# A change to a kernel

A Trainium2 kernel in raw Bass. Each change is traced through the code before it is run; then its result is given, and at the end why.

## The inputs

From the reference program:

~~~python
D_MODEL = 1024
BATCH = 1
SEQ = 256
DEPTH = 2
DEC_BATCH = 8
DEC_SEQ = 1
PAST_LEN = 1024
PAGE_SIZE = 128
BRANCH_W = D_MODEL // 2
HEAD_DIM = 64
ROPE_THETA = 500000.0
EPS = 1e-6
NEG = -1e30
FORCE = 1e9
Q_BLOCK = 128
HG_HEADS = 4
HG_K = BRANCH_W // HG_HEADS
HG_V = BRANCH_W // HG_HEADS
HG_CHUNK = 64
DSA_HEADS = BRANCH_W // HEAD_DIM
DSA_KV_HEADS = 2
IDX_HEADS = 8
IDX_DIM = 64
DSA_TOPK = 256
NSA_HEADS = BRANCH_W // HEAD_DIM
NSA_KV_HEADS = 2
CMP_BLOCK = 32
CMP_STRIDE = 16
CMP_HIDDEN = HEAD_DIM
SEL_BLOCK = 64
SEL_TOPN = 16
WINDOW = 512
DSA_KV_W = DSA_KV_HEADS * HEAD_DIM
NSA_KV_W = NSA_KV_HEADS * HEAD_DIM
IN_SPLITS = (
    HG_HEADS * HG_K, HG_HEADS * HG_K, HG_HEADS * HG_V, BRANCH_W,
    DSA_HEADS * HEAD_DIM, DSA_KV_W, DSA_KV_W, IDX_HEADS * IDX_DIM, IDX_DIM, IDX_HEADS, BRANCH_W,
    NSA_HEADS * HEAD_DIM, NSA_KV_W, NSA_KV_W, NSA_KV_W, NSA_KV_W, NSA_KV_W, NSA_KV_W, NSA_HEADS * 3, BRANCH_W,
    D_MODEL, D_MODEL, D_MODEL,
)
def setup_inputs(seed: int = 0) -> dict:
    key = jax.random.key(seed)
    ks = jax.random.split(key, 20)
    nrm = lambda k, shape, scale: scale * jax.random.normal(k, shape, jnp.float32)
    n_pages = PAST_LEN // PAGE_SIZE
    n_used = DEC_BATCH * n_pages
    n_phys = n_used + (n_used + 3) // 4
    page_table = jax.random.permutation(ks[2], n_phys)[:n_used].reshape(DEC_BATCH, n_pages).astype(jnp.int32)
    wc = min(WINDOW, PAST_LEN)
    return {
        'x_prompt': nrm(ks[0], (BATCH, SEQ, D_MODEL), 1.0),
        'x_sample': nrm(ks[1], (DEC_BATCH, DEC_SEQ, D_MODEL), 1.0),
        'cache_kv': nrm(ks[3], (DEPTH, n_phys, PAGE_SIZE, CACHE_W), 1.0),
        'page_table': page_table,
        'state_win': nrm(ks[4], (DEPTH, DEC_BATCH, wc, WIN_W), 1.0),
        'state_hgrn': nrm(ks[5], (DEPTH, DEC_BATCH, HG_HEADS, HG_K, HG_V), 0.3),
        'norm_g': 1.0 + nrm(ks[6], (DEPTH, D_MODEL), 0.02),
        'w_in': nrm(ks[7], (DEPTH, D_MODEL, IN_COLS), D_MODEL ** -0.5),
        'hgrn_lb_logits': nrm(ks[8], (DEPTH, HG_HEADS * HG_K), 0.5),
        'hgrn_onorm_g': 1.0 + nrm(ks[9], (DEPTH, HG_HEADS * HG_V), 0.02),
        'dsa_qk_norm_g': 1.0 + nrm(ks[10], (DEPTH, 2, HEAD_DIM), 0.02),
        'dsa_idx_k_norm_g': 1.0 + nrm(ks[11], (DEPTH, IDX_DIM), 0.02),
        'nsa_qk_norm_g': 1.0 + nrm(ks[12], (DEPTH, 4, HEAD_DIM), 0.02),
        'nsa_cmp_pe': nrm(ks[13], (DEPTH, 2, CMP_BLOCK, HEAD_DIM), 0.1),
        'nsa_cmp_w1': nrm(ks[14], (DEPTH, 2, CMP_BLOCK * HEAD_DIM, CMP_HIDDEN), (CMP_BLOCK * HEAD_DIM) ** -0.5),
        'nsa_cmp_b1': nrm(ks[15], (DEPTH, 2, CMP_HIDDEN), 0.01),
        'nsa_cmp_w2': nrm(ks[16], (DEPTH, 2, CMP_HIDDEN, HEAD_DIM), CMP_HIDDEN ** -0.5),
        'w_branch': nrm(ks[17], (DEPTH, 3, BRANCH_W, D_MODEL), BRANCH_W ** -0.5),
        'w_out': nrm(ks[18], (DEPTH, D_MODEL, D_MODEL), D_MODEL ** -0.5),
    }
def setup_inputs(seed=0):
    import zlib
    import numpy as np
    out = dict(_drawn_inputs(seed))
    spreads = {}
    factors = {'hgrn_onorm_g': 5.776,
     'dsa_qk_norm_g': 7.088,
     'dsa_idx_k_norm_g': 6.094,
     'nsa_qk_norm_g': 4.405,
     'nsa_cmp_pe': 5.228,
     'nsa_cmp_b1': 43.758}
    for name, (base, spread) in spreads.items():
        noise = np.random.default_rng([zlib.crc32(name.encode()), seed]).standard_normal(out[name].shape)
        drawn = base * np.exp(spread * noise) if base else spread * noise
        out[name] = jnp.asarray(drawn.astype(out[name].dtype))
    for name, factor in factors.items():
        out[name] = (out[name] * factor).astype(out[name].dtype)
    return out
~~~

## The kernel

This version passes the check below. Parts that the changes do not touch are left out, as marked.

~~~python
import numpy as np
import concourse.bass as bass
from concourse import mybir
from contextlib import ExitStack
F32 = mybir.dt.float32
I32 = mybir.dt.int32
ALU = mybir.AluOpType
ACT = mybir.ActivationFunctionType
AXX = mybir.AxisListType.X
D = 1024
LP = 256
NS = 8
# ... lines 13 to 18 left out
HD = 64
NH = 8
# ... lines 21 to 32 left out
ROWS = NS * NH
# ... lines 34 to 43 left out
Z_IQ, Z_DQ, Z_NQ, Z_IK, Z_DK, Z_NCK, Z_NSK, Z_NWK, Z_NCV, Z_IW, Z_NWV, Z_DV, Z_NSV, Z_HQ = (
    0, 4, 8, 12, 13, 14, 15, 16, 17, 18, 19, 20, 21, 24)
NZ = 28
# ... lines 47 to 88 left out
SLAB_FROM, NSLAB = {}, 0
# ... lines 90 to 99 left out
for _n in FRONT + BACK + GATES:
    if _n in SLAB_OF and _n not in SEVEN:
        for _j, _job in enumerate(SLAB_OF[_n][2]):
# ... lines 103 to 123 left out
def constants():
# ... lines 125 to 153 left out
    c["seq_rows"][:] = p[:, None] % 32 == np.arange(ROWS)[None, :] // NH
    c["own_32"][:] = p[:, None] % 32 == np.arange(NS)[None, :]
    c["own_s"][:] = p[:, None] % ROWS // NH == np.arange(NS)[None, :]
# ... lines 157 to 165 left out
def slab_layout(name, w_in, w_branch, w_out):
    if name in SLAB_OF:
        cols = []
        for g, (col, width) in enumerate(SLAB_OF[name][1]):
# ... lines 170 to 233 left out
def branch_gate_rows():
    m = np.zeros((4, 32, 3, 4, 128), np.float32)
    for h in range(NH):
# ... lines 237 to 239 left out
def hybrid_step(nc, x_cols, pages_kv, page_table, state_win, win_k, win_v, state_hgrn, weights, small_w, cmp_w1,
                const, gate_rows, y_cols, z_keys, z_vals, p_hgrn, s_win, s_hgrn):
    ctx = ExitStack()
    with ctx:
# ... lines 244 to 254 left out
        QF = sb("QF", [128, 3, 64])
        QC = sb("QC", [128, 2, NS * (ROWS + NH)])
# ... lines 257 to 281 left out
        arena = sb("arena", [128, ARENA])
        def at(off, *shape, rows=128):
            n = int(np.prod(shape))
            assert off + n <= ARENA, (off, shape)
            v = arena[0:rows, off:off + n]
            if len(shape) == 2:
                v = v.rearrange("p (a b) -> p a b", a=shape[0])
            if len(shape) == 3:
                v = v.rearrange("p (a b c) -> p a b c", a=shape[0], b=shape[1])
            if len(shape) == 4:
                v = v.rearrange("p (a b c d) -> p a b c d", a=shape[0], b=shape[1], c=shape[2])
            return v
        Z = at(0, NZ, LT)
        vrow = at(7392, 3, 384)
        HVs, HK, od, dqk, FQ = at(11680, 128), at(11808, 128), at(11936, 128), at(12064, NS), at(12192, 4, ROWS)
        VD = at(18208, NS, 128)
        HSQ = at(26528, 4 * LT)
        HO = at(25472, 4, LT)
        HV = at(10656, 2, BW)
        RL = at(12192, 2, 384)
        acc = at(12960, 384)
        msk = at(13728, 384)
        QI = at(13344, 4 * 80)
# ... lines 305 to 313 stand in the diff
        S = at(14112, NS, 4, 128)
        E_ = at(18208, 4, LP)
        D_ = at(19232, 4, LP)
        M_ = at(20256, 2, 1024)
        cb = at(22304, 4, LP)
        kT = at(23360, 4, LT)
        fT = at(24416, 4, LT)
        AT = at(25472, 3, 4, 128)
        SX = (at(18208, 2, 512), at(19232, 2, 1024))
        PT = (at(21280, 2, 512), at(16128, 2, 1024))
        OC = at(22816, 3, 4, LP)
        SC = at(25888, 2, NH, NCP)
# ... lines 326 to 331 left out
        PTC = at(20480, NH, LP)
# ... lines 333 to 354 left out
        in_w1 = w1_flat[:, NS * (ROWS + NH):NS * (ROWS + NH) + 5 * LT]
# ... lines 356 to 379 left out
        class Steps:
# ... lines 381 to 384 left out
            def __call__(self, r, step):
                return r * self.n + (self.steps.index(step) + 1 + self.lead * self.n)
            def before(self, r, step):
                assert self.lead
                return r * self.n + (self.steps.index(step) + 1)
            def mark(self, step):
                assert self.steps[self.done % len(self.steps)] == step, (step, self.steps, self.done)
# ... lines 392 to 409 left out
        proj_ready, proj_free = sem("proj_ready"), sem("proj_free")
# ... lines 411 to 415 left out
        grp_a = Steps("grp_a", ["sq k", "rs k", "sq dq", "rs dq", "sq nq", "rs nq"])
        grp_p = Steps("grp_p", ["ss k", "ss dq", "ss nq"])
        grp_v = Steps("grp_v", ["zr iq", "zr k", "zr dq", "zr nq"])
        N7 = range(len(SEVEN))
        sv_p = Steps("sv_p", [f"{b} {i}" for i in N7 for b in "abc"])
        sv_v = Steps("sv_v", ["T", "S 0", "S 1"] + sum([[f"a {i}", f"b {i}", f"c {i}"] + [f"S {i + 2}"] * (i < 4) + ["S 6"] * (i == 5) for i in N7], []))
        rows_p = Steps("rows_p", ["rows"])
        rows_a = Steps("rows_a", ["rows"])
        pidx_p = Steps("pidx_p", ["iw"] + [f"dot {h}" for h in range(NH)])
        pidx_a = Steps("pidx_a", ["iw"] + [f"relu {h}" for h in range(NH)])
        pidx_v = Steps("pidx_v", [f"acc {h}" for h in range(NH)] + ["mask"])
        sidx_v = Steps("sidx_v", ["qf", "iwd", "iws", "new", "flat", "left out"])
# ... lines 428 to 462 left out
        halves = (slice(0, HD), slice(HD, 128))
        HEADS = (0, 4, 1, 5, 2, 6, 3, 7)
        eight = [slice(32 * h, 32 * h + NS) for h in range(4)]
        all4 = slice(0, 96 + NS)
        quarter = [slice(32 * h, 32 * h + 32) for h in range(4)]
        seq_cols = slice(LP, LT)
        ranked = slice(TOPK_P, LT)
        attn = [(0, Z_DQ, Z_DK), (1, Z_NQ, Z_NSK), (2, Z_NQ, Z_NWK)]
# ... lines 471 to 475 left out
        def stationary(name, job, k):
            return slab_view(name)[:, k, job[2]:job[2] + job[3]]
# ... lines 478 to 484 left out
        def outputs_of(i):
            z0, z1 = ((fT if job[0] == "F" else Z)[:, job[1], :] for job in SLAB_OF[SEVEN[i]][2])
            return z0[:, 0:HT], z0[:, HT:LT], z1[:, 0:HT], z1[:, HT:LT]
        def slab_sources(name, l):
            n = SLAB_COLS[name]
            src = weights[l, SLAB_FROM[name]:SLAB_FROM[name] + 128 * n].rearrange("(p c) -> p c", p=128)
# ... lines 491 to 493 left out
            return [(dst[:, i:j], src[:, i:j]) for i, j in zip(cuts, cuts[1:])]
        def queries_of(a, s):
            o = s * (ROWS + NH) - s % NPAIR * NH
            return QC[:, a, o:o + 32]
# ... lines 498 to 503 left out
        def load_index_keys(engine, l, pair, pages):
            for i in range(NPG):
                for h in range(2):
                    if (2 * pair + h, i) in pages:
                        engine.dma_start(ikT[halves[h], pair, i * PAGE:(i + 1) * PAGE], page_of("index", l, pages[2 * pair + h, i]))\
# ... lines 509 to 529 left out
        def _(sp):
# ... lines 531 to 533 left out
            for l in range(DEPTH):
                l1 = bass.ds(l, 1)
                def send(name):
# ... lines 537 to 550 left out
                    for i, (dst, src) in enumerate(slab_sources(name, l)):
                        if name == "iq0":
                            sp.dma_start(dst, src).then_inc(iq_in[i], 16)
                            if l == 0 and i < 3:
                                x_columns(i + 1)
                        elif name == "iq1":
                            sp.dma_start(dst, src).then_inc(iq1_in[i], 16)
                        else:
                            sp.dma_start(dst, src).then_inc(slab_in[slot], 16)
# ... lines 560 to 640 left out
        def _(pool):
# ... lines 642 to 646 left out
            for l in range(DEPTH):
# ... lines 648 to 654 left out
                pool.dma_start(z_keys[l], Z[:, Z_IK:Z_IW, :]).then_inc(rows_out, 16)
                pool.dma_start(z_vals[l], Z[:, Z_NWV:Z_NSV + 1, :]).then_inc(rows_out, 16)
# ... lines 657 to 665 left out
                for u, h2 in enumerate(halves):
                    for kv, z in enumerate((Z_NCK, Z_NCV)):
                        for g, h in enumerate(halves):
                            nc.gpsimd.tensor_copy(XP[h2, kv, :, 18 * g:18 * g + NPB],
                                                  Z[h, z, 0:LP].rearrange("p (n t u) -> p t n u", t=ST, u=2)[:, :, :, u])
                            nc.gpsimd.tensor_copy(XP[h2, kv, :, 18 * g + NPB:18 * g + 18],
                                                  peT[h2, kv, :].rearrange("p (k t u) -> p t k u", t=ST, u=2)[:, :, :, u])
# ... lines 673 to 708 left out
        def is_T(job):
            return job[0] not in "VS"
        @block.tensor
        def _(pe):
# ... lines 713 to 723 left out
            for l in range(DEPTH):
                def project(name, only=None):
# ... lines 726 to 730 left out
                    for j, job in enumerate(jobs):
# ... lines 732 to 734 left out
                        if n < 4:
                            if l:
                                pe.wait_ge(nx_v.sem, nx_v(l - 1, f"x {4 + n}"))
                            for k in range(KD):
# ... lines 739 to 742 left out
                                last = mm(ps[:, n, ranked], stationary(name, job, k), XG[:, k, ranked], start=(k == 0), stop=(k == KD - 1))
# ... lines 744 to 747 left out
                        pe.wait_ge(proj_free, l * NJOB + (n + 1))
                        if is_T(job):
                            for k in range(KD):
                                if n == 4:
                                    pe.wait_ge(norm_v.sem, norm_v(l, f"hT {k}"))
                                last = mm(ps[0:job[3], n % 2, 0:LT], v[:, k, job[2]:job[2] + job[3]], hT[:, k, :], start=(k == 0), stop=(k == KD - 1))
                            last.then_inc(proj_ready, 1)
                        elif job[0] == "S":
                            heads = [slab_view(f"hi{i // 2}")[:, :, 128 * (i % 2):128 * (i % 2) + 128] for i in range(4)]
                            for k in range(KD):
                                for i in range(4):
                                    last = mm(ps[eight[i], n % 2, 0:128], hT[:, k, seq_cols], heads[i][:, k, :], start=(k == 0), stop=(k == KD - 1))
                            last.then_inc(proj_ready, 1)
                        else:
                            o, width = job[2], job[3]
# ... lines 763 to 771 left out
                def seven(i):
# ... lines 773 to 780 left out
                    elif i == 1:
                        pe.wait_ge(proj_free, l * NJOB + JOB_AT["dkv", 1] + 1 + 2)
# ... lines 783 to 799 left out
                    elif i == 6:
                        pe.wait_ge(proj_free, l * NJOB + JOB_AT["nq1", 1] + 1 + 2)
                    product(c[:, 0], a22, TS7[:, 3]).then_inc(sv_p.sem, sv_p.mark(f"c {i}"))
                def first_pair():
                    for k in range(KD):
# ... lines 805 to 807 left out
                        for n, job in enumerate(SLAB_OF["iq0"][2]):
                            if l and k == 0:
                                pe.wait_ge(nx_v.sem, nx_v(l - 1, f"x {4 + n}"))
                            last = mm(ps[:, n, ranked], stationary("iq0", job, k), XG[:, k, ranked], start=(k == 0), stop=(k == KD - 1))
                            if k == KD - 1:
                                last.then_inc(proj_ready, 1)
                def group(step):
                    name = step[3:]
# ... lines 816 to 838 left out
                seven(6)
                group("ss nq")
                project("hf1", 0)
                pe.wait_ge(sv_v.sem, sv_v(l, "c 6"))
                project("hf1", 1)
                project("hq0", 0)
                pe.wait_ge(grp_a.sem, grp_a(l, "rs nq"))
                for t in range(3):
                    n = 128 if t < 2 else NS
                    cols = slice(t * 128, t * 128 + n)
                    for i, z in enumerate((Z_DV, Z_NSV, Z_NWV)):
                        last = nc.tensor.transpose(ps[0:n, 2 + t, 128 * i:128 * i + 128], Z[:, z, cols], ident)
# ... lines 851 to 857 stand in the diff
                def dots(n):
                    if n >= 2:
                        pe.wait_ge(pidx_a.sem, pidx_a(l, f"relu {n - 2}"))
                    h = HEADS[n]
                    r, j, bank = halves[h // 4], h % 4, 4 + n % 2
                    mm(ps[:, bank, 0:128], Z[r, Z_IQ + j, 0:128], Z[r, Z_IK, 0:128], start=True, stop=True)
                    mm(ps[:, bank, 128:384], Z[r, Z_IQ + j, 128:256], Z[r, Z_IK, 0:256], start=True, stop=True)\
                        .then_inc(pidx_p.sem, pidx_p.mark(f"dot {n}"))
                def key_scores(pair):
                    for i in range(2):
                        pe.wait_ge(ik_in[pair][i], (l + 1) * NPG * 16)
                    for i, h2 in enumerate(halves):
                        last = mm(ps[h2, 6, :], QI[:, pair * ROWS:(pair + 1) * ROWS], ikT[:, pair, i * 512:i * 512 + 512],
# ... lines 871 to 875 left out
                iwd = iwD.rearrange("p s h -> p (s h)")
                mm(ps[0:NS, 3, 0:64], ones[0:NS, 0:NS], iwd, start=True, stop=True)
                mm(ps[0:NS, 3, 64:128], Z[0:HD, Z_IK, seq_cols], QF[0:HD, 0, :], start=True, stop=True)
                for h2 in halves:
                    last = mm(ps[h2, 6, 0:NS], iwd, ones[0:NS, 0:NS], start=True, stop=True)
# ... lines 881 to 894 left out
                Zq = Z[:, Z_HQ:Z_HQ + 4, :]
                pe.wait_ge(hg_v.sem, hg_v(l, "f"))
                for t in range(2):
                    for h in range(4):
                        last = mm(ps[:, 2 + t, h * 128:h * 128 + 128], kT[:, h, t * 128:t * 128 + 128], Zq[:, h, t * 128:t * 128 + 128], start=True, stop=True)
# ... lines 900 to 902 left out
                def level_blocks(i):
                    if i < 5:
                        return [(h, h) for h in halves]
                    if i == 5:
                        return [(slice(r, r + 32), slice(r + 32, r + 64)) for r in (0, 64)]
                    return [(halves[0], halves[1])]
# ... lines 909 to 945 left out
                for q in range(4):
                    h2 = halves[q // 2]
                    last = mm(ps[eight[q], 7, 0:NQ], iwS[h2], RI[h2, (q % 2) * NQ:(q % 2) * NQ + NQ], start=True, stop=True)
# ... lines 949 to 956 left out
                pe.wait_ge(proj_free, l * NJOB + JOB_AT["hi1", 0] + 4)
                for h in range(4):
                    c = slice(h * 128, h * 128 + 128)
# ... lines 960 to 970 left out
                for h in range(4):
                    last = mm(ps[eight[h], 5, 0:128], kT[:, h, seq_cols], ident, start=True, stop=True)
# ... lines 973 to 976 left out
                for h in range(4):
                    c = slice(h * 128, h * 128 + 128)
# ... lines 979 to 981 left out
                for h in range(4):
                    last = mm(ps[eight[h], 2, 0:NS], Zq[:, h, seq_cols], kT[:, h, seq_cols], start=True, stop=True)
# ... lines 984 to 1009 left out
                def scores(a, t):
                    _, zq, zk = attn[a]
                    for j in range(4):
                        for g, r in enumerate(halves):
                            q = Z[r, zq + j, t * 128:t * 128 + 128]
                            if t == 0:
                                last = mm(ps[:, g, j * 128:j * 128 + 128], q, Z[r, zk, 0:128], start=True, stop=True)
                            else:
                                last = mm(ps[:, 2 + 2 * g + j // 2, (j % 2) * 256:(j % 2) * 256 + 256], q, Z[r, zk, 0:256], start=True, stop=True)
# ... lines 1019 to 1022 left out
                pe.wait_ge(proj_free, l * NJOB + NJOB + 2)
# ... lines 1024 to 1029 left out
                for a in range(3):
# ... lines 1031 to 1040 left out
                    for t in range(2):
# ... lines 1042 to 1047 left out
                        for kb in range(t + 1):
                            for g, r in enumerate(halves):
# ... lines 1050 to 1074 left out
                for t in range(2):
                    for h in (0, 4, 1, 5, 2, 6, 3, 7):
                        r, j = halves[h // 4], h % 4
                        last = mm(ps[:, 4 + 2 * (h // 4) + t, j * NCP:j * NCP + NCP], Z[r, Z_NQ + j, t * 128:t * 128 + 128], ckP[r, 0:NCP], start=True, stop=True)
# ... lines 1079 to 1084 left out
                for t in range(2):
                    for h in range(NH):
# ... lines 1087 to 1090 left out
                for t in range(2):
                    for g, r in enumerate(halves):
# ... lines 1093 to 1098 left out
                for c in range(3):
                    if c:
                        pe.wait_ge(cp_v.sem, cp_v(l, f"gb {c - 1}"))
                    for j in range(4):
                        r = slice(32 * j, 32 * j + 24)
# ... lines 1104 to 1113 left out
                def page_scores(u):
                    p, hf = u // 2, u % 2
                    for a, o in enumerate((K_DSA, K_SEL)):
# ... lines 1117 to 1158 left out
                for a, (h, c) in enumerate(((halves[0], 0), (halves[1], 0), (halves[0], NS))):
# ... lines 1160 to 1178 left out
                mm(ps[halves[1], 3, 0:NSEL], PTc[0:NCS, :], K("cover", NCS), start=True, stop=True).then_inc(dc_p.sem, dc_p.mark("imp"))
                for b in range(NS):
                    mm(ps[eight[b % 4], 7, b // 4 * 128:b // 4 * 128 + 128], PTc[0:NCS, b * NH:(b + 1) * NH], CV[0:NCS, b, :], start=True, stop=True)
                pe.wait_ge(dc_v.sem, dc_v(l, "imp"))
                mm(ps[halves[1], 3, 0:NSEL], K("group_sum")[halves[1], :], dr[halves[1], 0:NSEL], start=True, stop=True)\
# ... lines 1184 to 1196 left out
                for a in range(3):
                    for b in range(NS):
                        mm(ps[eight[b % 4], 4 * (b // 4) + a, 0:128], pn8[:, a * ROWS + b * NH:a * ROWS + (b + 1) * NH], vn[:, a, :],
# ... lines 1200 to 1202 left out
                for k in (1, 0):
                    for i in range(NPG):
                        for a in range(2):
                            for q in range(4):
                                b = 4 * k + q
                                mm(ps[eight[q], 4 * k + a, 0:128], PTd[:, 2 * i + a, b * NH:(b + 1) * NH], V[:, b, i, a, :],
                                   start=False, stop=i == NPG - 1)
                    for i in range(4):
                        for q in range(4):
                            b = 4 * k + q
                            last = mm(ps[eight[q], 4 * k + 2, 0:128], PTd[:, 2 * NPG + i, b * NH:(b + 1) * NH], Vw[:, b, i, :], start=False, stop=i == 3)
# ... lines 1214 to 1216 left out
                for k in range(2):
                    for a in range(4):
                        last = nc.tensor.transpose(ps[:, 6 + k, a * 128:a * 128 + 96 + NH], so[all4, k, a * 128:a * 128 + 128], ident[all4, all4])
# ... lines 1220 to 1247 left out
        IW_SCALE = NH ** -0.5 * HD ** -0.5
        taken = float(np.float32(TAKEN))
        @block.scalar
        def _(act):
            A = nc.scalar.activation
            def copy(out, in_, scale=1.0):
                return A(out, in_, ACT.Copy, scale=scale)
            def silu_gates(a):
                y = Y[:, a].rearrange("p a j t -> p (a j t)")
                A(y, y, ACT.Silu)
            act.sem_inc(proj_free, 2)
            small_loads(nc.scalar, 0)
            act.wait_ge(init_done, 2)
            for l in range(DEPTH):
                A(spare[:, :], epsb[:, :], ACT.Ln)
                for k in range(KD):
# ... lines 1264 to 1267 left out
                    A(SQX[:, k, :], xT[:, k, :], ACT.Square).then_inc(norm_a.sem, norm_a.mark(f"sq {k}"))
                act.wait_ge(norm_p.sem, norm_p(l, "sum"))
                A(rstd, ps[:, 7, 0:LT], ACT.Ln, scale=1.0 / D, bias=epsb[:, :])
                act.drain()
                A(rstd, rstd, ACT.Exp, scale=-0.5).then_inc(norm_a.sem, norm_a.mark("rstd"))
                act.sem_inc(proj_free, 4)
                if l == 0:
                    act.wait_ge(lb_v, 1)
                    A(lbl[:, 0:DEPTH, :], lbl[:, 0:DEPTH, :], ACT.Exp).then_inc(lb_a, 1)
                def evacuate(name, only=None):
                    for j, job in enumerate(SLAB_OF[name][2]):
                        if only not in (None, j):
                            continue
                        n = JOB_AT[name, j]
# ... lines 1282 to 1289 stand in the diff
                                last = copy(HVs[eight[i], :], ps[eight[i], n % 2, 0:128])
                            last.then_inc(proj_free, 1)
                            continue
                        if name == "ikw":
                            b, i, _ = SQUARES[Z_IK]
                            for h in halves:
                                copy(Z[h, Z_IK, :], ps[0:HD, n % 2, 0:LT])
                                A(SQ[b][h, i, :], ps[0:HD, n % 2, 0:LT], ACT.Square)
                            copy(Z[0:56, Z_IW, :], ps[HD:120, n % 2, 0:LT]).then_inc(proj_free, 1)
                            continue
                        if job[0] == "Y":
                            copy(Y[:, job[1] // 4, job[1] % 4, :], src).then_inc(proj_free, 1)
                            continue
                        if job[1] in SQUARES and job[0] == "T":
                            b, i, group = SQUARES[job[1]]
                            copy(Z[:, job[1], :], src)
                            A(SQ[b][:, i, :], src, ACT.Square).then_inc(proj_free, 1)
                            if job[1] == (Z_NWK if group == "k" else GROUPS[group][0] + 3):
                                act.drain().then_inc(grp_a.sem, grp_a.mark(f"sq {group}"))
                            continue
                        if job[0] == "T":
                            A(Z[0:job[3], job[1], :], src, ACT.Silu if name[:2] == "hq" else ACT.Copy).then_inc(proj_free, 1)
                            continue
                        w, o = job[3], job[4]
                        copy(HV[:, :, o:o + w], ps[:, n % 2, :].rearrange("p (t c) -> p t c", t=2)[:, :, 0:w]).then_inc(proj_free, 1)
                def squares(i):
                    act.wait_ge(sv_v.sem, sv_v(l, f"c {i}"))
                    for job in SLAB_OF[SEVEN[i]][2]:
                        if job[1] in SQUARES:
                            b, c, group = SQUARES[job[1]]
                            A(SQ[b][:, c, :], Z[:, job[1], :], ACT.Square)
                            if job[1] == (Z_NWK if group == "k" else GROUPS[group][0] + 3):
                                act.drain().then_inc(grp_a.sem, grp_a.mark(f"sq {group}"))
                def roots(name):
                    n = GROUPS[name][1]
                    act.wait_ge(grp_p.sem, grp_p(l, f"ss {name}"))
                    act.wait_ge(grp_v.sem, grp_v(l, f"zr {BEFORE[name]}"))
                    A(T1[:, 0:n, :], ps[:, 2:2 + n, 0:LT], ACT.Ln, bias=epsb[:, :])
                    act.drain()
                    A(T1[:, 0:n, :], T1[:, 0:n, :], ACT.Exp, scale=-0.5).then_inc(grp_a.sem, grp_a.mark(f"rs {name}"))
                for name in FRONT[2:]:
                    if name in SEVEN:
                        squares(SEVEN.index(name))
                    elif name in SLAB_OF:
# ... lines 1334 to 1346 stand in the diff
                    copy(vrow[0:n, t, :], ps[0:n, 2 + t, 0:384])
                act.drain().then_inc(rows_a.sem, rows_a.mark("rows"))
                evacuate("hq0", 1)
                act.wait_ge(pidx_p.sem, pidx_p(l, "iw"))
                copy(iwP, ps[:, 2, 0:2 * NH].rearrange("p (t h) -> p t h", t=2), IW_SCALE).then_inc(pidx_a.sem, pidx_a.mark("iw"))
                act.wait_ge(sidx_p.sem, sidx_p(l, "iwb"))
                copy(iwB[0:NS, :], ps[0:NS, 3, 0:64], IW_SCALE)
                A(i2, ps[0:NS, 3, 64:128], ACT.Relu)
                act.drain().then_inc(sidx_a.sem, sidx_a.mark("new"))
                def relus(n):
                    act.wait_ge(pidx_p.sem, pidx_p(l, f"dot {n}"))
                    if n >= 2:
                        act.wait_ge(pidx_v.sem, pidx_v(l, f"acc {n - 2}"))
                    A(RL[:, n % 2, :], ps[:, 4 + n % 2, 0:384], ACT.Relu).then_inc(pidx_a.sem, pidx_a.mark(f"relu {n}"))
                relus(0)
                relus(1)
                evacuate("hq1", 0)
                for n in range(2, 6):
                    relus(n)
                evacuate("hq1", 1)
# ... lines 1367 to 1370 left out
                A(D_, fT[:, :, 0:LP], ACT.Ln).then_inc(hg_a.sem, hg_a.mark("ln"))
                evacuate("hi0")
                DE = (E_, D_)
                for i in range(2):
                    act.wait_ge(hg_v.sem, hg_v(l, f"d {i}"))
                    A(DE[i], DE[i], ACT.Exp).then_inc(hg_a.sem, hg_a.mark(f"e {i}"))
                evacuate("hi1", 0)
                act.wait_ge(skey_p.sem, skey_p(l, "dot 3"))
                A(RI, ps[:, 6, :], ACT.Relu).then_inc(sidx_a.sem, sidx_a.mark("relu"))
                evacuate("hi1", 1)
                gates = iter(GATE_JOBS)
                mixes = iter(range(NMIX))
                def take(bank, func=ACT.Copy):
# ... lines 1384 to 1387 left out
                    A(mix_at[n], ps[:, bank, 0:LT], func).then_inc(mx_a.sem, mx_a.mark(f"m {n}"))
                for i in range(2, 9):
                    act.wait_ge(hg_v.sem, hg_v(l, f"d {i}"))
                    A(DE[i % 2], DE[i % 2], ACT.Exp).then_inc(hg_a.sem, hg_a.mark(f"e {i}"))
                    evacuate(*next(gates))
                act.wait_ge(hg_p.sem, hg_p(l, "a 7"))
                copy(AT[:, 2, :, :], ps[:, 6, :].rearrange("p (h t) -> p h t", h=4)).then_inc(hg_a.sem, hg_a.mark("far"))
                evacuate(*next(gates))
                act.wait_ge(hg_p.sem, hg_p(l, "o"))
                for t in range(2):
                    last = copy(HO[:, :, t * 128:t * 128 + 128], ps[:, 6 + t, :].rearrange("p (h t) -> p h t", h=4))
                last.then_inc(hg_a.sem, hg_a.mark("o"))
                evacuate(*next(gates))
                act.wait_ge(hg_p.sem, hg_p(l, "kfT"))
                copy(M_[:, 1, :].rearrange("p (b c) -> p b c", b=2), ps[:, 2:4, :]).then_inc(hg_a.sem, hg_a.mark("kfT"))
                act.wait_ge(hg_p.sem, hg_p(l, "kd"))
                copy(HK[all4], ps[all4, 5, 0:128]).then_inc(hg_a.sem, hg_a.mark("kd"))
                evacuate(*next(gates))
                act.wait_ge(hg_p.sem, hg_p(l, "sfin"))
                copy(cb[:, :, 0:128], ps[:, 4, :].rearrange("p (h v) -> p h v", h=4)).then_inc(hg_a.sem, hg_a.mark("sfin"))
                evacuate(*next(gates))
                act.drain()
                silu_gates(slice(0, 2))
                act.wait_ge(hg_p.sem, hg_p(l, "od"))
                copy(od[all4], ps[all4, 5, 128:256]).then_inc(hg_a.sem, hg_a.mark("od"))
                act.wait_ge(hg_p.sem, hg_p(l, "odT"))
                copy(HO[:, :, seq_cols], ps[:, 4, 0:128].rearrange("p (h s) -> p h s", h=4)[:, :, 0:NS]).then_inc(hg_a.sem, hg_a.mark("odT"))
                act.drain()
                A(HSQ, HO.rearrange("p h t -> p (h t)"), ACT.Square).then_inc(hg_a.sem, hg_a.mark("sq"))
                A(spare[:, :], epsb[:, :], ACT.Ln)
# ... lines 1418 to 1420 left out
                A(hsq[:, 0:2, :], ps[:, 4:6, 0:352], ACT.Ln, scale=1.0 / 128, bias=epsb[:, :])
                A(hsq[:, 2, :], ps[:, 0, 0:352], ACT.Ln, scale=1.0 / 128, bias=epsb[:, :]).then_inc(hg_a.sem, hg_a.mark("ln ss"))
                act.drain()
                A(HSQ, HSQ, ACT.Exp, scale=-0.5).then_inc(hg_a.sem, hg_a.mark("rs"))
                evacuate(*next(gates))
                def exps(a):
                    for t, g in GH:
# ... lines 1428 to 1430 left out
                        for j in range(4):
                            A(x[:, j, :], x[:, j, :], ACT.Exp, scale=-1.0, bias=st[:, c + j:c + j + 1], accum_out=sa[:, c + j:c + j + 1])
# ... lines 1433 to 1438 left out
                for a in range(3):
                    for t, g in GH:
# ... lines 1441 to 1448 left out
                        copy(PT[t][:, g, :].rearrange("p (b c) -> p b c", b=n), ps[:, b:b + n, :]).then_inc(at_a.sem, at_a.mark(f"pt {a}{t}{g}"))
# ... lines 1450 to 1452 left out
                copy(hB[0:HD], ps[HD:128, 0:2, 1:18])
                copy(hB[HD:128], ps[0:HD, 0:2, 18:35]).then_inc(cp_a.sem, cp_a.mark("hb"))
                silu_gates(slice(2, 3))
                act.wait_ge(cp_v.sem, cp_v(l, "sum"))
                for kv in range(2):
                    last = A(hidP[:, kv, 0:NCP], hS[:, kv, 0:NCP], ACT.Silu, bias=hbias[:, kv:kv + 1])
# ... lines 1459 to 1461 left out
                copy(ckP[:, 0:NCP], ps[:, 4, 0:NCP])
                copy(cvP[0:NCP, :], ps[0:NCP, 5, 0:128]).then_inc(cp_a.sem, cp_a.mark("out"))
# ... lines 1464 to 1466 left out
                A(SC, SC, ACT.Exp).then_inc(cp_a.sem, cp_a.mark("e"))
                for q in range(4):
                    last = A(nbs[32 * q:32 * q + 24, :], Z[32:56, Z_IW, :], ACT.Exp, scale=-1.0)
# ... lines 1470 to 1473 left out
                copy(PTC[0:NCP].rearrange("p h t -> p (h t)").rearrange("p (b c) -> p b c", b=4), ps[0:NCP, 0:4, :]).then_inc(cp_a.sem, cp_a.mark("t"))
                take(7)
                act.wait_ge(cp_p.sem, cp_p(l, "o"))
                for g in (1, 0):
                    r, b = halves[g], 5 + 2 * g
                    copy(OC[r, 0, :, 128:256], ps[r, b, :].rearrange("p (j t) -> p j t", j=4)).then_inc(cp_a.sem, cp_a.mark(f"ev {b}"))
# ... lines 1480 to 1483 left out
                def shift(p):
                    act.wait_ge(pg_p.sem, pg_p(l, f"u {2 * p + 1}"))
                    lo, hi = halves
                    copy(hb[lo], pair_blocks(p, hi)[:, :, 1:, 0])
                    copy(hb[hi], pair_blocks(p, lo)[:, :, 0:NCS, 1]).then_inc(dc_a.sem, dc_a.mark(f"hb {p}"))
                def hidden(p):
                    act.wait_ge(dc_v.sem, dc_v(l, f"sum {p}"))
                    x = hs.rearrange("p (e v) n -> p v e n", e=2)
                    for kv in range(2):
                        last = A(hid[:, kv], x[:, kv], ACT.Silu, bias=hbias[:, kv:kv + 1])
                    last.then_inc(dc_a.sem, dc_a.mark(f"hid {p}"))
                def take_compressed(p):
                    act.wait_ge(dc_p.sem, dc_p(l, f"w {p}"))
                    copy(ckd.rearrange("p (e q) n -> p q e n", e=2)[:, p], ps[:, 6 + p % 2, 0:2 * NCS].rearrange("p (e n) -> p e n", e=2))
                    copy(CV[0:NCS].rearrange("p (e q) n -> p q e n", e=2)[:, p], ps[0:NCS, 6 + p % 2, 128:384].rearrange("p (e n) -> p e n", e=2))\
# ... lines 1499 to 1505 left out
                copy(SS[:, 0:PAST].rearrange("p (b c) -> p b c", b=2), ps[:, 0:2, :], SCALE)
                for th in range(2):
                    copy(SW[0:ROWS, 256 * th:256 * th + 256], ps[halves[th], 2, 0:256], SCALE)
# ... lines 1509 to 1513 left out
                A(sc4[0:ROWS, 0:NCS], sc4[0:ROWS, 0:NCS], ACT.Exp, bias=st[0:ROWS, 40:41], accum_out=sa[0:ROWS, 40:41])
                act.drain().then_inc(dc_a.sem, dc_a.mark("e cmp"))
                A(SW[0:ROWS, 0:WIN + 1], SW[0:ROWS, 0:WIN + 1], ACT.Exp, bias=st[0:ROWS, 44:45], accum_out=sa[0:ROWS, 44:45])
# ... lines 1517 to 1519 left out
                copy(PTc[0:NCS, :], ps[0:NCS, 4, 0:ROWS]).then_inc(dc_a.sem, dc_a.mark("t cmp"))
                take(6)
                act.wait_ge(dc_v.sem, dc_v(l, "masked"))
                A(SS[:, 0:PAST + 1], SS[:, 0:PAST + 1], ACT.Exp, bias=st[:, 43:44], accum_out=sa[:, 43:44])
# ... lines 1524 to 1526 left out
                for i in range(2):
                    copy(PTd[:, 8 * i:8 * i + 8, :].rearrange("p i r -> p (i r)"), ps[:, 2 + 4 * i, :])
                copy(PTd[:, 16:20, :].rearrange("p i r -> p (i r)"), ps[:, 4, 0:256])
                copy(pn8, ps[0:NS, 4, 256:448])
                act.drain().then_inc(dc_a.sem, dc_a.mark("PT"))
                take(3)
                take(3, ACT.Sigmoid)
                act.drain()
                for a in range(3):
                    if a == 0:
                        act.wait_ge(back_in, l * 16 + 16)
                    for x in sig[a]:
                        last = A(x, x, ACT.Sigmoid)
                    last.then_inc(ga_a.sem, ga_a.mark(f"sg {a}"))
                take(3, ACT.Sigmoid)
        @block.vector
        def _(ve):
            TT, TS, STT, TC = nc.vector.tensor_tensor, nc.vector.tensor_scalar, nc.vector.scalar_tensor_tensor, nc.vector.tensor_copy
# ... lines 1545 to 1555 left out
            for q, h in enumerate(quarter):
# ... lines 1557 to 1587 left out
            for l in range(DEPTH):
                def scaled(n):
                    name, j = ("iq0", "iq1")[n // 2], n % 2
                    ve.wait_ge(proj_ready, l * NJOB + (n + 1))
                    TT(Z[:, SLAB_OF[name][2][j][1], ranked], ps[:, n, ranked], rstd[:, ranked], ALU.mult).then_inc(iq_v.sem, iq_v.mark(f"q {n}"))
                ve.memset(Z[:, Z_IQ:Z_IQ + 4, 0:TOPK_P], 0.0)
# ... lines 1594 to 1627 left out
                def first_bank(i):
                    a, c11 = banks_of(i)[0], outputs_of(i)[0]
                    ve.wait_ge(sv_p.sem, sv_p(l, f"a {i}"))
                    TC(u2, a[:, 0])
# ... lines 1632 to 1648 left out
                zq = Z[:, Z_IQ:Z_IQ + 4, ranked]
                turned, kept = T2[:, 0:4, ranked], T1[:, 0:4, ranked]
                def rotation(name, step):
                    z, n, _, cols = GROUPS[name]
                    x, turned, kept = Z[:, z:z + n, :], T2[:, 0:n, :], T1[:, 0:n, :]
                    ve.drain()
                    if step == 0:
                        ve.wait_ge(grp_a.sem, grp_a(l, f"rs {name}"))
                        for i in range(n):
                            c = cols[i]
                            STT(Z[:, z + i, :], Z[:, z + i, :], gains[:, c:c + 1], T1[:, i, :], ALU.mult, ALU.mult)
                    if step == 1:
                        nc.vector.stream_shuffle(turned, x, ROTATED)
                    if step == 2:
                        TT(kept, x, cosb(n), ALU.mult)
                    if step == 3:
                        TT(turned, turned, sinb(n), ALU.mult)
                    if step == 4:
                        TT(x, kept, turned, ALU.add).then_inc(grp_v.sem, grp_v.mark(f"zr {name}"))
                sums_of(0)
                sums_of(1)
                for i in range(4):
# ... lines 1671 to 1675 left out
                    if i == 1:
                        TT(turned, turned, sinb(4)[:, :, ranked], ALU.mult)
                        ve.drain()
                        TT(zq, kept, turned, ALU.add).then_inc(grp_v.sem, grp_v.mark("zr iq"))
# ... lines 1680 to 1685 left out
                rotation("k", 0)
                first_bank(5)
                rotation("k", 1)
                second_bank(5)
                third_bank(5)
                rotation("k", 2)
                rotation("k", 3)
                rotation("k", 4)
                sums_of(6)
                first_bank(6)
                rotation("dq", 0)
                second_bank(6)
# ... lines 1698 to 1705 stand in the diff
                qf = QF[:, :, :].rearrange("p a (s h) -> p a s h", s=NS)
# ... lines 1707 to 1720 stand in the diff
                    .then_inc(sidx_v.sem, sidx_v.mark("iwd"))
                ve.memset(QI, 0.0)
                ve.drain()
                qi = QI.rearrange("p (a x) -> p a x", a=4)
                for u, h2 in enumerate(halves):
                    for g, h in enumerate(halves):
                        TC(qi[h2, :, u * NH + 4 * g:u * NH + 4 * g + 4], Z[h, Z_IQ:Z_IQ + 4, LP + u:LT:2].rearrange("p j a -> p a j"))
                ve.wait_ge(sidx_p.sem, sidx_p(l, "iwb"))
                STT(iwS, ps[:, 6, 0:NS], IW_SCALE, K("own_s"), ALU.mult, ALU.mult)
                ve.drain().then_inc(sidx_v.sem, sidx_v.mark("iws"))
                for n, h in enumerate(HEADS):
                    ve.wait_ge(pidx_a.sem, pidx_a(l, f"relu {n}"))
# ... lines 1733 to 1738 stand in the diff
                        ve.drain()
                        nc.vector.match_replace(acc[:, c], top8[:, :], acc[:, c], taken)
                        ve.drain()
                ve.wait_ge(sidx_a.sem, sidx_a(l, "new"))
                TT(i2, i2, iwB[0:NS, :], ALU.mult)
                ve.drain()
                TT(i2, i2, K("seq_rows", NS), ALU.mult)
                ve.drain()
                ve.memset(scores_in[0:96, NQ:NQ + 1], taken)
                RED(scores_in[eight[3], NQ:NQ + 1], i2, AXX, ALU.add)
                ve.drain().then_inc(sidx_v.sem, sidx_v.mark("new"))
                ve.wait_ge(hg_a.sem, hg_a(l, "gates"))
                for h in range(4):
                    TS(kT[:, h, :], kT[:, h, :], lb1[:, h:h + 1], None, ALU.mult)
                    TS(fT[:, h, :], fT[:, h, :], lb1[:, h:h + 1], lb[:, h:h + 1], ALU.mult, ALU.add)
# ... lines 1754 to 1760 left out
                q, k = Z[:, Z_HQ:Z_HQ + 4, 0:LP], kT[:, :, 0:LP]
                tot = cb.rearrange("p h (c t) -> p h c t", c=4)[:, :, :, 63]
                def decays(i):
                    d = DE[i % 2]
                    if i <= 6:
# ... lines 1766 to 1772 left out
                        else:
                            TC(o[:, :, 1, :], b[:, :, 1, :])
                    else:
# ... lines 1776 to 1780 left out
                        if i == 7:
                            TC(o[:, :, 2, :], b[:, :, 2, :])
# ... lines 1783 to 1794 left out
                def merge(i, banks, level):
                    ve.wait_ge(hg_p.sem, hg_p(l, "a diag" if i < 0 else f"a {i}"))
                    rest()
                    if i < 0:
                        areas = [(slice(0, 128), slice(0, 128))]
                    elif i < 6:
                        areas = [(h, h) for h in halves]
                    else:
                        areas = [halves]
# ... lines 1804 to 1817 left out
                def best_of_pairs():
                    for a in (0, 2):
                        TC(pairs_[eight[a]], sorted_[eight[a + 1]])
# ... lines 1821 to 1824 left out
                def sort_pairs():
                    r, x, o = slice(0, 64 + NS), sorted_, pairs_
# ... lines 1827 to 1833 left out
                def threshold():
                    one = eight[0]
                    TC(pairs_[one], sorted_[eight[2]])
# ... lines 1837 to 1843 left out
                    for q in range(1, 4):
                        TC(tkv[eight[q], 0:1], tkv[one, 0:1])
                    ve.drain()
                def compared(step):
                    if step == 0:
                        TS(dropped[all4], scores_in[all4], sgn[all4], tkv[all4, 0:1], ALU.mult, ALU.is_lt)
                    if step == 1:
                        TS(equal[all4], scores_in[all4], sgn[all4], tkv[all4, 0:1], ALU.mult, ALU.is_equal)
                    if step == 2:
                        ve.drain()
                        RED(tkv[all4, 2:3], dropped[all4], AXX, ALU.add)
                    if step == 3:
                        ve.drain()
                        RED(tkv[all4, 3:4], equal[all4], AXX, ALU.add)
                def limits(step):
                    one, counts = eight[0], tkv[0:NS, 4:12].rearrange("p (k q) -> p q k", q=4)
                    ve.drain()
                    if step == 0:
                        for q in range(4):
                            TC(counts[:, q, :], tkv[eight[q], 2:4])
                    if step == 1:
                        RED(tkv[one, 1:2], tkv[one, 4:12], AXX, ALU.add)
                    if step == 2:
                        TS(tkv[one, 1:2], tkv[one, 1:2], float(TOPK_S - 4 * (NQ + 1)), None, ALU.add)
                    if 3 <= step <= 5:
                        q = step - 2
                        TT(tkv[one, 3 + q:4 + q], tkv[one, q if q == 1 else 2 + q:q + 1 if q == 1 else 3 + q], tkv[one, 7 + q:8 + q], ALU.subtract)
                    if step == 6:
                        for q in range(1, 4):
                            TC(tkv[eight[q], 1:2], tkv[one, 3 + q:4 + q])
                def dropped_ties(step):
                    ve.drain()
                    if step == 0:
                        nc.vector.tensor_tensor_scan(rank[all4], ones[all4, 0:1].to_broadcast([96 + NS, NQ + 1]), equal[all4], 0.0, ALU.mult, ALU.add)
                    if step == 1:
                        STT(equal[all4], rank[all4], tkv[all4, 1:2], equal[all4], ALU.is_gt, ALU.mult)
                    if step == 2:
# ... lines 1881 to 1907 left out
                TT(FQ[:, :, 0:ROWS:NS + 1], Z[:, Z_HQ:Z_HQ + 4, seq_cols], fT[:, :, seq_cols], ALU.mult).then_inc(hg_v.sem, hg_v.mark("fq"))
                TT(VD[all4], HVs[all4].unsqueeze(1).to_broadcast([96 + NS, NS, 128]),
                   K("own_32")[all4].unsqueeze(2).to_broadcast([96 + NS, NS, 128]), ALU.mult).then_inc(hg_v.sem, hg_v.mark("vd"))
                top_keys(slice(0, 128))
                top_keys(slice(128, 384))
# ... lines 1913 to 1916 left out
                TC(msk[0:TOPK_P, 0:128], causal[0:TOPK_P, 0:128])
# ... lines 1918 to 1922 left out
                for i in range(2):
                    ve.wait_ge(hg_p.sem, hg_p(l, f"kv {i}"))
                    for h in range(4):
                        for s in range(4):
                            x = S[:, 4 * i + s, h, :]
                            c = LP + 4 * i + s
                            STT(x, x, fT[:, h, c:c + 1], ps[:, (2, 3, 6, 7)[h], s * 128:s * 128 + 128], ALU.mult, ALU.add)
                    ve.drain().then_inc(hg_v.sem, hg_v.mark(f"sn {i}"))
                def masked(a, t):
                    ve.wait_ge(at_p.sem, at_p(l, f"s {a}{t}"))
                    m = (msk if a == 0 else causal)[:, (0, 128)[t]:(128, 384)[t]]
                    for g in range(2):
                        x = SX[t][:, g, :].rearrange("p (j s) -> p j s", j=4)
                        c, w = 8 * t + 4 * g, 128 * (t + 1)
                        for j in range(4):
                            x_ps = ps[:, g, j * 128:j * 128 + 128] if t == 0 else ps[:, 2 + 2 * g + j // 2, (j % 2) * 256:(j % 2) * 256 + 256]
                            nc.vector.tensor_tensor_reduce(out=x[:, j, :], in0=x_ps, in1=m, scale=-SCALE, scalar=LARGEST, op0=ALU.add, op1=ALU.min,
# ... lines 1940 to 2079 left out
                TC(d17, ps[lo, 3, 0:NSEL]).then_inc(dc_v.sem, dc_v.mark("imp"))
# ... lines 2081 to 2195 left out
~~~

## The check

Each version is built for the chip and then run in the instruction-level simulator with its race detector on. The run must end, and the outputs must be finite and agree with the reference within bounds. A version can fail by a data race, a semaphore race, a deadlock, NaN or inf, wrong values, a read of memory that it has not written, or a refusal by the build. The simulator fills memory that was never written with NaN and refuses most reads of bytes that still belong to an earlier tile. The race detector takes semaphore waits and drains, with what follows from them, as order. Queue order serves between TensorE's matmuls and transposes, except in the row-tile case below; on another engine it does not order a compute instruction's write after an earlier compute instruction's read, whatever the distance. It also counts as data races, when nothing orders them, two engines on one PSUM bank and 32-partition quadrant, reads included; two matmuls from different row tiles of one tiling mode into one bank and quadrant; and two Pool instructions in which different Q7 cores both read or both write the same 16 partitions, the cores being counted from each operand's start partition. A wait on an engine's compute instruction covers its earlier compute instructions. Most reads of SBUF or PSUM bytes last written under another tensor's name are refused, padding included.

## Change 1, to the kernel above

~~~diff
--- before.py
+++ after.py
@@ -305,9 +305,9 @@
         iwS = at(13664, NS)
         RI = at(14112, PAST // 2)
         ikT = at(14112, 4, PAST)
-        iwD = at(19528, NS, NH)[0:NS]
-        iwP = at(19592, 2, NH)
-        i2 = at(19608, 64)[0:NS]
+        iwD = at(30000, NS, NH)[0:NS]
+        iwP = at(30064, 2, NH)
+        i2 = at(30080, 64)[0:NS]
         SQ = (at(18208, 5, LT), at(22168, 4, LT))
         T1 = at(19528, 5, LT)
         T2 = at(20848, 5, LT)
@@ -851,7 +851,6 @@
                 last.then_inc(rows_p.sem, rows_p.mark("rows"))
                 project("hq0", 1)
                 pe.wait_ge(rows_a.sem, rows_a(l, "rows"))
-                pe.wait_ge(grp_v.sem, grp_v(l, "zr nq"))
                 for t in range(2):
                     last = nc.tensor.transpose(ps[:, 2, t * NH:t * NH + NH], Z[0:NH, Z_IW, t * 128:t * 128 + 128], ident[0:NH, 0:NH])
                 last.then_inc(pidx_p.sem, pidx_p.mark("iw"))
@@ -1282,8 +1281,7 @@
                         act.wait_ge(proj_ready, l * NJOB + (n + 1))
                         src = ps[0:min(job[3], 128), n % 2, 0:LT]
                         if job[0] == "F":
-                            A(fT[:, job[1], :], src, ACT.Sigmoid)
-                            A(kT[:, job[1], :], src, ACT.Sigmoid, scale=-1.0).then_inc(proj_free, 1)
+                            copy(fT[:, job[1], :], src).then_inc(proj_free, 1)
                             continue
                         if job[0] == "S":
                             for i in range(4):
@@ -1334,13 +1332,15 @@
                         evacuate(name)
                     elif name[:2] == "ss":
                         roots(name[3:])
+                evacuate("hf1", 0)
+                roots("nq")
+                evacuate("hf1", 1)
+                evacuate("hq0", 0)
                 act.wait_ge(sv_v.sem, sv_v(l, "c 6"))
-                A(kT[:, 0:2, :], fT[:, 0:2, :], ACT.Sigmoid, scale=-1.0)
                 act.drain()
-                A(fT[:, 0:2, :], fT[:, 0:2, :], ACT.Sigmoid)
-                roots("nq")
-                evacuate("hf1")
-                evacuate("hq0", 0)
+                A(kT, fT, ACT.Sigmoid, scale=-1.0)
+                act.drain()
+                A(fT, fT, ACT.Sigmoid)
                 act.wait_ge(rows_p.sem, rows_p(l, "rows"))
                 for t in range(3):
                     n = 128 if t < 2 else NS
@@ -1698,8 +1698,8 @@
                 third_bank(6)
                 for step in range(1, 5):
                     rotation("dq", step)
-                for step in range(5):
-                    rotation("nq", step)
+                rotation("nq", 0)
+                rotation("nq", 1)
                 ve.wait_ge(rows_a.sem, rows_a(l, "rows"))
                 rest()
                 ve.drain()
@@ -1707,14 +1707,9 @@
                 for g, h in enumerate(halves):
                     hh = slice(4 * g, 4 * g + 4)
                     TC(qf[0:HD, 0, :, hh], Z[h, Z_IQ:Z_IQ + 4, seq_cols].rearrange("p j s -> p s j"))
-                    TC(qf[h, 1, :, hh], Z[h, Z_DQ:Z_DQ + 4, seq_cols].rearrange("p j s -> p s j"))
-                    TC(qf[h, 2, :, hh], Z[h, Z_NQ:Z_NQ + 4, seq_cols].rearrange("p j s -> p s j"))
                 for i, z in enumerate((Z_DK, Z_NSK, Z_NWK)):
                     TC(kn[:, i, :], Z[:, z, seq_cols])
                 TC(vn[:, :, :], vrow[0:NS, 2, :].rearrange("p (i c) -> p i c", i=3))
-                ve.drain()
-                for a in range(2):
-                    TC(QC[:, a, :].rearrange("p (b x) -> p b x", b=NS)[:, :, 0:NH], qf[:, 1 + a, :, :])
                 ve.drain().then_inc(sidx_v.sem, sidx_v.mark("qf"))
                 i8 = ident[0:NS, 0:NH]
                 TT(iwD, Z[0:NH, Z_IW, seq_cols].unsqueeze(2).to_broadcast([NH, NS, NH]), i8.unsqueeze(1).to_broadcast([NH, NS, NH]), ALU.mult)\
@@ -1733,6 +1728,19 @@
                     for t, c in enumerate((slice(0, 128), slice(128, 384))):
                         STT(acc[:, c], RL[:, n % 2, c], iwP[:, t, h:h + 1], causal[:, c] if n == 0 else acc[:, c], ALU.mult, ALU.add)
                     ve.drain().then_inc(pidx_v.sem, pidx_v.mark(f"acc {n}"))
+                    if n == 1:
+                        rotation("nq", 2)
+                        rotation("nq", 3)
+                    if n == 5:
+                        rotation("nq", 4)
+                        ve.drain()
+                        for g, h2 in enumerate(halves):
+                            hh = slice(4 * g, 4 * g + 4)
+                            TC(qf[h2, 1, :, hh], Z[h2, Z_DQ:Z_DQ + 4, seq_cols].rearrange("p j s -> p s j"))
+                            TC(qf[h2, 2, :, hh], Z[h2, Z_NQ:Z_NQ + 4, seq_cols].rearrange("p j s -> p s j"))
+                        ve.drain()
+                        for a in range(2):
+                            TC(QC[:, a, :].rearrange("p (b x) -> p b x", b=NS)[:, :, 0:NH], qf[:, 1 + a, :, :])
                 def top_keys(c):
                     for _ in range(TOPK_P // 8):
                         nc.vector.max(top8[:, :], acc[:, c])
~~~

### Trace

1. The hunks, in order.
 - Arena views `iwD`, `iwP` and `i2` move from 19528/19592/19608 to 30000/30064/30080.
 - PE drops its wait on `grp_v` "zr nq" before the `iw` transposes into bank 2.
 - The "F" evacuation becomes one raw copy to `fT`, with one `proj_free` increment.
 - ACT order becomes `hf1` 0, `roots("nq")`, `hf1` 1, `hq0` 0, wait "c 6", drain, sigmoid to `kT`, drain, sigmoid in `fT`.
 - DVE keeps only steps 0 and 1 of "nq" before the rows wait.
 - The `QF` rows 1 and 2 and the `QC` copies leave the "qf" block.
 - In the index loop, steps 2 and 3 run at n = 1; step 4 plus the QF/QC copies run at n = 5.

2. Arena offsets. With LT = 264, `T1` is 19528 to 20848 and `T2` is 20848 to 22168. The old `iwD` (64), `iwP` (16) and `i2` (64) lay inside `T1`. "nq" step 2 now writes `T1` at n = 1 while `iwP` is read for every n and `i2` is read after the loop. Old offsets would collide; the new ones occupy 30000 to 30144. Printed views reach 27584 (`HSQ`, 26528 + 1056). `ARENA`, and the views on left-out lines, are not visible, so neither `assert off + n <= ARENA` nor another occupant of 30000 can be decided. Nothing printed overlaps.

3. Who writes the new bytes first? `iwD` by DVE TT before "iwd"; PE's `iwb` products follow it. `iwP` by ACT after "iw", with `pidx_a` "iw" before "relu 0", which DVE awaits before reading `iwP`. `i2` is written by ACT after "iwb", then a drain and "new", which DVE awaits. All are under the name `arena`. These close.

4. Removed PE wait: does something it covered lose its order? The `iw` transposes read `Z_IW`, written by ACT's `ikw` evacuation, long before "rows_a", which PE awaits. Bank 2 was last read by ACT's `copy(vrow[0:n, t, :], ps[0:n, 2 + t, 0:384])`, also before "rows_a".
 Do the `dots` read rotated `Z_IQ` and `Z_IK`? PE awaits `grp_a(l, "rs nq")`; ACT's `roots("nq")` awaits `grp_v` for `BEFORE["nq"]`, which by the step order is "zr dq". That DVE instruction comes after "zr iq" and "zr k", and a wait covers earlier instructions. Closed by that chain.

5. Does PE read `Z_NQ` or `Z_DQ` before "zr nq" now? The printed readers are `scores` and the `ckP` products, both after PE's `pe.wait_ge(hg_v.sem, hg_v(l, "f"))`. DVE marks "f" after the whole index loop, hence after n = 5. The same wait covers `QF` rows 1 and 2 and `QC` for later readers. The only printed early reader of QF is `QF[0:HD, 0, :]`, still copied before "qf". A left-out line waiting for "qf" alone and then reading `QC` cannot be excluded, but none is printed.

6. Semaphore order of `grp_v`: "zr iq", "zr k", "zr dq", "zr nq" are still marked in that order, once per layer. The next layer's marks come after n = 5, so `mark` asserts nothing. `sidx_v` still has qf, iwd, iws, new in order.

7. ACT against PE, for deadlock. PE: `seven(6)`, "ss nq", `hf1` 0, wait "c 6", `hf1` 1, `hq0` 0, wait "rs nq". ACT: `hf1` 0 needs only PE's first projection. `roots("nq")` needs "ss nq", already issued, and "zr dq", whose DVE path needs "rs dq" and the seventh product group, both earlier. PE's `hf1` 1 needs "c 6" from DVE. PE's `hq0` 0 needs, with the two initial counts, `hf1` 0 freed, which ACT does before `roots`. Then "rs nq" releases the row transposes, and ACT awaits "rows" after `hq0` 0. No cycle.

8. Index loop cycle? DVE at n = 1 has marked "acc 1" before steps 2 and 3, so "relu 3" is not held by it except in time. At n = 5, "acc 5" precedes step 4. ACT and PE printed steps between dot 0 and relu 5 wait on no "zr nq". `key_scores` waits for `ik_in`, whose load waits are partly left out; whether a queue there awaits "zr nq" is not shown, yet no printed line between makes "relu 5" depend on it.

9. PSUM. ACT now reads `hf1` 0's bank possibly while DVE reads group 6's banks. PE already writes that bank before its wait for "c 6", so a shared bank would collide for PE and DVE in the unmodified order too. PE puts `hf1` 1 behind "c 6", which fits the other bank being the shared one. `roots` reads banks 2 to 5, overwritten by PE only after "rs nq". The exact `banks_of(6)` is left out; the printed waits are consistent.

10. fT and kT. `hf1` writes raw slices 2 and 3; DVE writes slices 0 and 1 through `outputs_of(6)`, different bytes. Slice 2, at 24944 to 25208, is now written before "c 6"; the printed neighbours `SQ` (end 23224) and `T2` (end 22168) do not reach it. "c 6" then covers DVE's slices, and `act.drain()` covers ACT's copies before `A(kT, fT, ...)`. A second drain orders that read before the in-place sigmoid. Values equal the old ones: sigmoid(-x) and sigmoid(x). DVE reads them after "gates", marked by left-out ACT lines after these; the drain in "rows_a" also finishes both.

11. DVE hazards. Each `rotation` step begins with `ve.drain()`. Step 0's STT reads `T1` after "rs nq"; step 1 shuffles into `T2`. Between steps 1 and 2, the printed work touches `QF`, `kn`, `vn`, `iwD`, `QI` (13344 to 13664), `iwS`, and `acc` (12960 to 13344), none in `T1` or `T2`. ACT's `RL` is 12192 to 12960. ACT's Ln into `D_` (19232 to 20256) does overlap `T1`; it needs the bounded `fT`, which DVE produces after the loop, so its left-out wait must be past step 4 for the old values to be right.

12. n = 5 block: step 4 adds to `Z_NQ`, drain, copies to `QF` 1 and 2, drain, copies to `QC`. The later per-iteration drains finish them. `h2`, `g` and `hh` do not clobber the loop's `h`, which is next set by the loop. Start partitions 0 and 64 match between input and output, and all of it is SBUF on DVE. Legal.

13. Weighing. Every printed dependence closes. The riskiest new access is step 2's write of `T1` at n = 1 beside live index weights, closed by `iwP = at(30064, 2, NH)`. What remains is unseen: the occupant or bound at 30000, and a hidden waiter on "qf" or "zr nq". The forecast is a pass.

Verdict before the run: it passes the check (chance of passing: 77 in 100).

### Result

The version passed the check. It also gave the right result on a Trainium2 chip.

## Why change 1 passed

A near version failed with a data race:

~~~text
RaceCondition: Single-core race (core 0)
READ(arena) without proper synchronization with prior op WRITE(arena) which is Activation instruction #43, but this READ is only synchronized with Activation instructions through #41.
Prior Instruction I-7121 : ACT Activation wait:S[proj_ready]>=11 out=[dt.float32@arena_set+25208:[[30680, 128], [1, 264]]] in=[dt.float32@ps_set:[[4096, 128], [1, 264]], 0, 1, 0] func=ActivationFunctionType.Copy  update:S[proj_free]++1
Current Instruction I-7125 : ACT Activation wait:S[sv_v]>=29 out=[dt.float32@arena_set+23360:[[30680, 128], [1, 1056]]] in=[dt.float32@arena_set+24416:[[30680, 128], [1, 1056]], 0, -1, 0] func=ActivationFunctionType.Sigmoid 
~~~

From that version to this one:

~~~diff
--- before.py
+++ after.py
@@ -1338,4 +1338,5 @@
                 evacuate("hq0", 0)
                 act.wait_ge(sv_v.sem, sv_v(l, "c 6"))
+                act.drain()
                 A(kT, fT, ACT.Sigmoid, scale=-1.0)
                 act.drain()
~~~

The tightest place is in the ACT queue. `evacuate("hf1", 1)` copies raw values into slice 3 of `fT`, and `A(kT, fT, ACT.Sigmoid, scale=-1.0)` soon reads all four slices. The wait `sv_v(l, "c 6")` orders only the DVE writes of slices 0 and 1. PE issues the `hf1` 1 product after its own wait for "c 6", so that count says nothing about ACT's later copy. The `act.drain()` ahead of the sigmoid covers it.

The near version lacks just that line. Its message names the pair: I-7121 writes arena 25208, which is 24416 + 3 × 264, slice 3 of `fT`. I-7125 reads 1056 elements from 24416, synchronized only through Activation #41 while the write is #43. The second drain stands in both versions and orders that read before the in-place sigmoid.

The deciding rule is the checker's, seen in the message: ACT queue order does not order a read after a write. The Trainium skill's VectorE page agrees in kind: it says that AWS's compiler treats a same-engine read after a write as needing a semaphore, with stale ScalarE accumulator reads measured. Whether this pair would go stale on the chip, with other ACT work between, is not run.

The offsets also hold: `i2` ends at 30144, inside the 30680-element row that the message prints.

The trace in hindsight. The forecast was right. Step 10 decided it: it placed `act.drain()` between ACT's copies and `A(kT, fT, ...)`, the order that the near version lacks. Step 13 ranked the `T1` write at n = 1 as riskiest instead; that closure also holds.



Among others, steps 2, 3, 4, 5, 8, 9, 10 and 11 leaned partly on left-out lines: the occupant of 30000, the waits around "iwb", the value of `BEFORE["nq"]`, hidden waiters on "qf", the load waits behind `ik_in`, `banks_of(6)`, the ACT lines that mark "gates", and the wait before `D_` is written. The pass settles these for the simulator. The printed row of 30680 settles the bound from step 2.

To carry over. When evacuations on ACT are moved ahead of one wide ACT operation that reads all their slices, check that a drain or a wait covers the last ACT write. A wait on another engine's count may cover only that engine's slices.
